# A change to a kernel

A Trainium2 kernel in Tile. Each change is traced through the code before it is run; then its result is given, and at the end why.

## The inputs

From the reference program:

~~~python
D_MODEL = 1024
BATCH = 1
SEQ = 512
DEPTH = 2
HEAD_DIM = 64
ROT_DIM = HEAD_DIM // 4
ROPE_THETA = 500000.0
A_HEADS = (D_MODEL // 2) // (2 * HEAD_DIM)
B_HEADS = (D_MODEL // 2) // HEAD_DIM
KV_LORA = D_MODEL // 4
IDX_HEADS = 4
IDX_DIM = 64
TOPK_MAX = 256
QBLOCK = 128
C_WIDTH = D_MODEL // 2
CONV_W = 3
POOL_WINDOWS = (2, 4, 8, 16)
POOL_WIDTH = D_MODEL // 2
POOL_GROUP = POOL_WIDTH // len(POOL_WINDOWS)
MEM_LEN = 256
X_HEADS = 4
X_HEAD_DIM = D_MODEL // 8
D_FF = 4 * D_MODEL
EPS = 1e-6
N_EVEN = (DEPTH + 1) // 2
N_ODD = DEPTH // 2
EVEN_SPLITS = (A_HEADS * 2 * HEAD_DIM, A_HEADS * 2 * HEAD_DIM, A_HEADS * 2 * HEAD_DIM,
               B_HEADS * HEAD_DIM, KV_LORA, IDX_HEADS * IDX_DIM, IDX_DIM, IDX_HEADS)
EVEN_IN = sum(EVEN_SPLITS)
ODD_SPLITS = (C_WIDTH, C_WIDTH, C_WIDTH, POOL_WIDTH)
ODD_IN = sum(ODD_SPLITS)
DEPTH_2 = 1
MIX_WIDTH = D_MODEL
MLSTM_WIDTH = MIX_WIDTH // 2
ATTN_WIDTH = MIX_WIDTH - MLSTM_WIDTH
MLSTM_HEADS = 4
MLSTM_QKV_BLOCK = 4
def setup_inputs(seed=0):
    out = dict(first_inputs(seed))
    for name, value in second_inputs(seed + 1).items():
        if name != "x":
            out[name + "_2"] = value
    return out
def setup_inputs(seed=0):
    import zlib
    import numpy as np
    out = dict(_drawn_inputs(seed))
    spreads = {}
    factors = {'g_xattn': 8.0,
     'g_mem': 5.953,
     'gq_x': 8.0,
     'gk_x': 8.0,
     'g_kv_b': 5.274,
     'gq_b': 8.0,
     'gk_b': 7.635,
     'g_kidx': 3.253,
     'pool_scale': 3.425,
     'b_ada_2': 6.75,
     'norm1_g_2': 8.0,
     'conv_b_2': 8.0,
     'b_igate_2': 171.256,
     'b_fgate_2': 3.873,
     'mlstm_norm_g_2': 64.0,
     'mlstm_skip_2': 8.0,
     'q_norm_g_2': 8.0,
     'k_norm_g_2': 8.0,
     'rel_bias_2': 8.0,
     'norm2_g_2': 8.0,
     'b_router_2': 22.88}
    for name, (base, spread) in spreads.items():
        noise = np.random.default_rng([zlib.crc32(name.encode()), seed]).standard_normal(out[name].shape)
        drawn = base * np.exp(spread * noise) if base else spread * noise
        out[name] = jnp.asarray(drawn.astype(out[name].dtype))
    for name, factor in factors.items():
        out[name] = (out[name] * factor).astype(out[name].dtype)
    return out
~~~

## The kernel

This version passes the check below. Parts that the changes do not touch are left out, as marked.

~~~python
import math
from collections import deque
from contextlib import ExitStack
import numpy as np
import concourse.bass as bass
import concourse.tile as tile
from concourse import mybir
from concourse._compat import with_exitstack
F32 = mybir.dt.float32
F32R = mybir.dt.float32r
BF16 = mybir.dt.bfloat16
I32 = mybir.dt.int32
# ... lines 13 to 17 left out
D = 1024
S = 512
KT = D // 128
TT = S // 128
# ... lines 22 to 41 left out
class Net:
    def __init__(self, ctx, tc, a, out, stages=STAGES, tap=None):
# ... lines 44 to 52 left out
        self.experts = self.moe() if stages == ["moe"] else iter(())
# ... lines 54 to 68 left out
    def weave(self, main, *others):
        for _ in main:
            for g in others:
                next(g, None)
            self.tick()
    def evac(self, dst, src, scale=None):
# ... lines 75 to 81 left out
        else:
            nc.scalar.activation(dst, src, AF.Copy, scale=1.0 if scale is None else scale)
    def split(self, hi, lo, src, scale=None, eng=None):
        nc = self.nc
        eng = eng or nc.vector
        nc.scalar.activation(hi, src, AF.Copy, scale=1.0 if scale is None else scale)
        h = hi.bitcast(F32)
        if scale is None:
            eng.tensor_tensor(lo, src, h, op=OP.subtract)
        else:
            eng.scalar_tensor_tensor(lo, src, scale, h, op0=OP.mult, op1=OP.subtract)
# ... lines 93 to 97 left out
    def bank(self, shape, name):
        return self.ps.tile(shape, F32, tag="mm", name=name, bufs=6)
    def small(self, shape, tag, bufs=None):
        return self.sm.tile(shape, F32, tag=tag, name=tag, bufs=bufs)
    def wload(self, ap, kt, c):
# ... lines 103 to 112 left out
        self.split(hi, lo, raw, eng=nc.gpsimd if self.lo_pool and self.wflip else nc.vector)
# ... lines 114 to 131 left out
    def proj_tok(self, xh, xl, w, n, done, tiles=TT, kt=KT, group=TT):
# ... lines 133 to 136 left out
        for g in range(0, tiles, group):
            ps = {i: self.bank([128, n], "mm_tok") for i in range(g, min(g + group, tiles))}
            for c, (wh, wl) in enumerate(ws):
                for i, p in ps.items():
                    o = slice(i * 128, (i + 1) * 128)
# ... lines 142 to 146 left out
                yield
    def proj_feat(self, xh, xl, w, m, kt=KT, n=S, order=None):
        order = order or range(kt)
        per = max(1, CH // (kt * 128))
        for c in range(0, m, per):
            g = min(per, m - c)
            wh, wl = self.wload([w[:, c * 128:(c + g) * 128]], kt, g * 128)
            for j in range(g):
                ps = self.bank([128, n], "mm_feat")
                s = slice(j * 128, (j + 1) * 128)
                for k in order:
                    self.mm3(ps, wh[:, k, s], wl[:, k, s], xh[:, k], xl[:, k], k == order[0], k == order[-1])
                yield c + j, ps
# ... lines 160 to 164 left out
    def bcast_rows(self, cols, n=TT):
        nc = self.nc
        dg = self.wk.tile([128, n, 128], F32, tag="ss", name="diag", bufs=1)
        for t in range(n):
            nc.vector.tensor_scalar(dg[:, t], self.ident, cols[:, t:t + 1], None, op0=OP.mult)
        pb = self.bank([128, n * 128], "mm_bc")
# ... lines 171 to 188 left out
    def norm(self, gcol, row=False, src=None, n=S, xh=None, xl=None, even=False):
        src = self.xT if src is None else src
# ... lines 191 to 193 left out
        ss = self.squares(src, n, lambda k: self.split(xh[:, k], xl[:, k], src[:, k], gcol[:, k:k + 1]), even)
        rs, rb = self.rms_cols(ss, n, row)
        return xh, xl, rs, rb
    def rms_cols(self, ss, n, row):
# ... lines 198 to 203 left out
        nc.vector.tensor_scalar(v, pc, 1.0 / D, EPS, op0=OP.mult, op1=OP.add)
# ... lines 205 to 213 left out
    def setup(self):
# ... lines 215 to 225 left out
        self.xT = self.res.tile([128, KT, S], F32, name="xT")
        self.par = cp.tile([128, NCOL], F32, name="par")
        nc.scalar.dma_start(self.par, a["par"])
        for k in range(0, KT, 2):
            nc.sync.dma_start(self.xT[:, k:k + 2], a["xT"][k * 128:(k + 2) * 128].rearrange("(k p) s -> p k s", p=128))
# ... lines 231 to 261 left out
    def add_x(self, m, ps):
        self.nc.vector.tensor_tensor(self.xT[:, m], self.xT[:, m], ps, op=OP.add)
# ... lines 264 to 297 left out
    def rope_gain(self, pool, nm, sin, cos):
# ... lines 299 to 301 left out
        for h in range(2):
            o = slice(8 * h, 8 * h + 8)
# ... lines 304 to 321 left out
    def head_norm(self, dst, ps, nh, e, rs, vec=False):
# ... lines 323 to 326 left out
        if not vec:
            nc.scalar.activation(dst.rearrange("p h e -> p (h e)"), ps, AF.Copy, scale=sc)
# ... lines 329 to 334 left out
    def scores(self, qT, kT, n, mask=None, mask_at=0):
        nc = self.nc
        ps = self.bank([128, n], "at_s")
        nc.tensor.matmul(ps, qT, kT, start=True, stop=True)
        if mask is not None:
            nc.tensor.matmul(ps[:, mask_at:], self.identb, mask, start=False, stop=True, skip_group_check=True)
# ... lines 341 to 353 left out
    def even_mixer(self):
        nc, a = self.nc, self.a
        with ExitStack() as c:
# ... lines 357 to 380 left out
            def ckv(i, ps):
                o = slice(i * 128, (i + 1) * 128)
# ... lines 383 to 392 left out
                nc.scalar.activation(ck.rearrange("p j c -> p (j c)"), ps[:, 0:256], AF.Copy, scale=r[:, 0:1])
                nc.scalar.activation(kk[:, 0], ps[:, 256:320], AF.Copy, scale=r[:, 1:2])
                self.rope(kk[:, 0:1], 1, *tab["g_kidx"], i)
                nc.gpsimd.tensor_copy(kk[:, 1:2], kk[:, 0:1])
                def turn():
                    pt = self.transposes([ck[:, 0], ck[:, 1], kk.rearrange("p h e -> p (h e)")])
                    for j in range(2):
                        self.split(ckT[0][:, j, o], ckT[1][:, j, o], pt[:, j], self.g("g_kv_b")[:, j:j + 1])
                    self.evac(kiT[:, o], pt[:, 2], self.g("g_kidx"))
                self.later(2, turn)
            def qi(i, ps):
                q4 = mp.tile([128, 4, 64], F32, tag="ck", name="q4", bufs=2)
                nc.scalar.activation(q4.rearrange("p h e -> p (h e)"), ps[:, 0:256], AF.Copy, scale=rs[:, i:i + 1])
# ... lines 406 to 417 left out
            def select():
                yield
                isc = [None]
                for i in range(1, TT):
                    n = (i + 1) * 128
                    acc = mp.tile([128, n], F32, name=f"isc{i}")
                    for h in range(4):
                        b = slice(64 * (h % 2), 64 * (h % 2) + 64)
# ... lines 426 to 435 left out
                    yield
                for i in range(1, TT):
                    acc = isc[i]
                    for n in range(16):
# ... lines 440 to 442 left out
                        if n % 2:
                            yield
# ... lines 445 to 463 left out
            def proj_a():
                yield from self.proj_tok(xh, xl, w[:, 0:512], 512, heads(qaT, "gq_a", True))
                self.kaT = mp.tile([128, 4, S], F32, tag="kaT", name="kaT")
                yield from self.proj_tok(xh, xl, w[:, 512:1024], 512, heads(self.kaT, "gk_a", True))
                yield from self.proj_tok(xh, xl, w[:, 1024:1536], 512, values(va, True))
            kbT = mp.tile([128, 4, S], F32, name="kbT")
            vb = mp.tile([128, TT, S], F32, name="vb")
            def proj_b():
                wkv = a["w_kv_up_b"][0]
                yield from self.proj_tok(*ckT, wkv[:, 0:512], 512, heads(kbT, "gk_b", False), kt=2, group=1)
                yield from self.proj_tok(*ckT, wkv[:, 512:1024], 512, values(vb, False), kt=2, group=1)
                self.qbT = mp.tile([128, 4, S], F32, tag="e8", name="qbT")
                yield from self.proj_tok(xh, xl, w[:, 1536:2048], 512, heads(self.qbT, "gq_b", True), group=2)
            def attn_a():
                def norm_a(h, po, r0):
                    oa = self.wk.tile([128, TT, 128], F32, tag="hd", name="oa", bufs=4)
                    nc.scalar.activation(oa, po, AF.Copy)
# ... lines 481 to 490 left out
                    def turn():
                        pt = self.transposes([oa[:, t] for t in range(TT)])
                        self.split(yh[:, h], yl[:, h], pt.rearrange("p t c -> p (t c)"), self.g("g_sub_a"))
                    self.later(3, turn)
                def mix(h, i, po, r0, sums, p):
# ... lines 496 to 503 left out
                    def out():
                        for k in range(i + 1):
                            nc.tensor.matmul(po[:, i], PT[:, k], va[:, k, h * 128:(h + 1) * 128],
                                             start=k == 0, stop=k == i, skip_group_check=True)
                        if i == TT - 1:
                            norm_a(h, po, r0)
                    self.later(1, out)
                kaT = self.kaT
                for h in range(4):
                    po = self.bank([128, TT, 128], "mm_o")
                    r0 = self.small([128, TT], "a_r0")
                    for i in range(TT):
# ... lines 516 to 518 left out
                        for m in range(2):
                            b = slice(64 * m, 64 * m + 64)
                            ps = self.scores(qaT[b, h, i * 128:n], kaT[b, h, 0:n], n, self.caus, i * 128)
                            p.append(self.exp_rows(ps, n, sums[:, m:m + 1]))
                        self.later(1, lambda u=(h, i, po, r0, sums, p): mix(*u))
                        yield
            def attn_b():
                qbT = self.qbT
                for hp in range(4):
                    po = self.bank([128, S], "mm_o")
                    for i in range(TT):
                        n = (i + 1) * 128
                        P = []
                        for m in range(2):
                            b = slice(64 * m, 64 * m + 64)
# ... lines 534 to 536 left out
                        self.later(1, lambda u=(hp, i, po, P): mix_b(*u))
                        yield
            def mix_b(hp, i, po, P):
                n = (i + 1) * 128
                PT = []
                for m, (p, sums) in enumerate(P):
                    rr = self.small([128, 1], "b_r")
                    nc.vector.reciprocal(rr, sums)
                    if m:
                        nc.scalar.activation(p, p, AF.Copy, scale=rr)
# ... lines 547 to 549 left out
                def out():
                    for k in range(i + 1):
                        for m in range(2):
                            e = (2 * hp + m) * 64
                            nc.tensor.matmul(po[64 * m:64 * m + 64, i * 128:n], vb[:, k, e:e + 64], PT[m][:, k],
                                             start=k == 0, stop=k == i, skip_group_check=True)
                    if i == TT - 1:
                        self.split(yh[:, 4 + hp], yl[:, 4 + hp], po)
# ... lines 558 to 561 left out
            yh = self.xs.tile([128, KT, S], F32R, tag="xh", name="yh")
            yl = self.xs.tile([128, KT, S], F32R, tag="xl", name="yl")
            for j, _ in enumerate(pb):
                next(steps, None)
                if j < 8 or j % 2:
                    next(aa, None)
# ... lines 568 to 571 left out
            fill = iter(())
# ... lines 573 to 578 left out
            for m, ps in self.proj_feat(yh, yl, a["w_out_e"][0], KT):
                self.add_x(m, ps)
    def mem_kv(self, l, pool, tags):
# ... lines 582 to 591 left out
        yield
# ... lines 593 to 599 left out
        yield from self.proj_tok(mh, ml, a["wkv_x"][l][:, 0:512], 512, keys, tiles=2)
        yield from self.proj_tok(mh, ml, a["wkv_x"][l][:, 512:1024], 512,
                                 lambda i, ps: self.evac(v[:, i], ps, rs[:, i:i + 1]), tiles=2)
    def cross(self, l):
        nc, a = self.nc, self.a
        with ExitStack() as c:
# ... lines 606 to 613 left out
            fill = iter(())
# ... lines 615 to 618 left out
            yh = mp.tile([128, 4, S], F32R, name="yxh")
            yl = mp.tile([128, 4, S], F32R, name="yxl")
            def attend(i):
                o = slice(i * 128, (i + 1) * 128)
                po = self.bank([128, 4, 128], "mm_o")
                for hp in range(2):
                    ps = self.bank([128, 2, 256], "at_x")
# ... lines 626 to 638 left out
                    def turn(p=p, hp=hp):
                        PT = self.rows_T(p.rearrange("p m k -> p (m k)"), 4)
                        def out():
                            for m in range(2):
                                e = (2 * hp + m) * 128
                                for k in range(2):
                                    nc.tensor.matmul(po[:, 2 * hp + m], v[:, k, e:e + 128], PT[:, 2 * m + k],
                                                     start=k == 0, stop=k == 1, skip_group_check=True)
                            if hp == 1:
                                self.split(yh[:, :, o], yl[:, :, o], po)
# ... lines 649 to 659 left out
            while self.due:
                next(fill, None)
# ... lines 662 to 665 left out
            for m, ps in self.proj_feat(yh, yl, a["wo_x"][l], KT, kt=4):
# ... lines 667 to 669 left out
    def mlp(self, l):
        nc, a = self.nc, self.a
        G = 4
        with self.tc.tile_pool(name=f"mlp{l}", bufs=2) as hp, ExitStack() as c:
            self.lo_pool = False
            fill = iter(())
# ... lines 676 to 678 left out
            for f in range(0, 32, G):
                hh = hp.tile([128, G, S], F32R, tag="hh", name="hh")
                hl = hp.tile([128, G, S], F32R, tag="hl", name="hl")
                for j, ps in self.proj_feat(xh, xl, a["w_up"][l][:, f * 128:(f + G) * 128], G):
# ... lines 683 to 686 left out
                    self.split(hh[:, j], hl[:, j], u)
                for m, ps in self.proj_feat(hh, hl, a["w_down"][l][f * 128:(f + G) * 128], KT, kt=G):
                    self.add_x(m, ps)
                    if m % 2:
                        next(fill, None)
# ... lines 692 to 694 left out
    def odd_mixer(self):
        nc, a = self.nc, self.a
        with self.tc.tile_pool(name="mix1", bufs=2) as mp:
# ... lines 698 to 702 left out
            yh = mp.tile([128, KT, S], F32R, name="yh1", bufs=1)
            yl = mp.tile([128, KT, S], F32R, name="yl1", bufs=1)
# ... lines 705 to 708 left out
            for g in range(4):
# ... lines 710 to 723 left out
                def pooled(g=g, p=p):
                    ps = self.bank([128, S], "mm_p")
                    nc.tensor.matmul(ps, wpool[:, g], p, start=True, stop=True)
                    self.split(yh[:, 4 + g], yl[:, 4 + g], ps, self.g("pool_scale")[:, g:g + 1])
# ... lines 728 to 730 left out
            for c in range(4):
# ... lines 732 to 745 left out
                self.split(yh[:, c], yl[:, c], g2)
            self.drain()
            for m, ps in self.proj_feat(yh, yl, a["w_out_o"][0], KT):
                self.add_x(m, ps)
    def modulation(self, mp):
# ... lines 751 to 757 left out
        for g in range(3):
            ps = self.bank([128, 512], "mm_ada")
            for k in range(KT):
                wt = mp.tile([128, 2048], F32, tag="wada", name="wada", bufs=2)
                nc.sync.dma_start(wt, a["w_ada_2"][0, k * 128:(k + 1) * 128, g * 2048:(g + 1) * 2048])
                for j in range(4):
                    nc.tensor.matmul(ps[32 * j:32 * j + 1], cT[:, k:k + 1], wt[:, j * 512:(j + 1) * 512],
                                     start=k == 0, stop=k == KT - 1, skip_group_check=True,
                                     tile_position=(0, 32 * j))
                yield
# ... lines 768 to 770 left out
            yield
            pm = self.ps.tile([128, 16], F32, tag="tp", name="tp_m")
            for j in range(16):
                nc.tensor.matmul(pm[:, j:j + 1], row[:, j * 128:(j + 1) * 128], self.ones[0:1, 0:1],
                                 start=True, stop=True, skip_group_check=True)
            o = slice(16 * g, 16 * g + 16)
            nc.vector.tensor_tensor(mod[:, o], pm, self.g("b_ada_2")[:, o], op=OP.add)
    def norm_mod(self, gcol, i):
# ... lines 779 to 782 left out
        ss = self.squares(self.xT)
# ... lines 784 to 786 left out
        for k in range(KT):
            t = self.wk.tile([128, S], F32, tag="sq", name="nm")
            nc.scalar.activation(t, self.xT[:, k], AF.Copy, scale=gs[:, k:k + 1])
# ... lines 790 to 794 left out
    def mixer2(self):
# ... lines 796 to 801 left out
        with ExitStack() as c:
# ... lines 803 to 806 left out
            with tc.tile_pool(name="bias", bufs=1) as bp:
# ... lines 808 to 813 left out
                for j in range(2):
                    ps = self.bank([8, 512], "mm_b")
# ... lines 816 to 829 left out
            def part(off, nh, first):
                def done(i, ps):
                    o = slice(i * 128, (i + 1) * 128)
# ... lines 833 to 856 left out
            def tok():
                for c0, n, off, nh, first in ((1424, 384, 0, 6, 6), (1808, 384, 0, 4, 12), (2192, 384, 0, 0, 16)):
                    yield from self.proj_tok(xh, xl, w[:, c0:c0 + n], n, part(off, nh, first))
            self.weave(self.proj_tok(xh, xl, w[:, 1024:1424], 400, part(16, 6, 0)))
            cell = self.mlstm(mp, lp, gt, xm, og)
            prep = iter(lambda: next(cell), False)
            next(prep)
            nc.vector.memset(xm[:, :, 0:2], 0.0)
            nc.vector.memset(xm[:, :, 2 + S:], 0.0)
            for m, ps in self.proj_feat(xh, xl, w[:, 0:1024], 8):
# ... lines 867 to 870 left out
                next(prep, None)
# ... lines 872 to 878 left out
            yh = self.y = self.xs.tile([128, KT, S], F32R, tag="xh", name="yh"), \
                self.xs.tile([128, KT, S], F32R, tag="xl", name="yl")
            self.at = c2.enter_context(tc.tile_pool(name="mix2a", bufs=2))
            dil = self.dilated(qT, kT, v, tbd)
            for n in range(29):
                next(cell)
                if n % 5 in (0, 2, 4):
                    next(dil, None)
# ... lines 887 to 892 left out
            for _ in cell:
                next(proj)
# ... lines 895 to 898 left out
        for r in proj:
            if r:
                m, ps = r
                nc.vector.scalar_tensor_tensor(self.xT[:, m], ps, self.mod[:, 16 + m:17 + m], self.xT[:, m],
                                               op0=OP.mult, op1=OP.add)
                next(self.experts, None)
    def proj_late(self, xh, xl, w, m, early, late, group=4):
# ... lines 906 to 909 left out
        for c in range(m):
            ws[c] = self.wload([w[:, c * 128:(c + 1) * 128]], KT, 128)
            ps[c] = self.bank([128, S], "mm_feat")
            for j in range(0, len(early), 3):
                part(c, early[j:j + 3])
                if c < group:
                    yield None
            if c >= group - 1:
                for d in range(0 if c == group - 1 else c, c + 1):
                    part(d, late)
                    yield d, ps[d]
    def mlstm(self, mp, lp, gt, xm, og):
        nc, a = self.nc, self.a
        E = lp.tile([128, 3, 4, 4], F32, name="E")
        for j, nm in enumerate(("w_q_blk_2", "w_k_blk_2", "w_v_blk_2")):
            nc.scalar.dma_start(E[:, j], a[nm][0].rearrange("(c b) i j -> (b i) c j", c=4))
# ... lines 926 to 957 left out
        yield True
        for j in range(3):
            for h in range(4):
                nc.vector.tensor_tensor(bd[:, j, h].rearrange("p (b j) -> p b j", j=4),
                                        E[:, j, h, None].to_broadcast([128, 32, 4]),
                                        bm[:, :, None].to_broadcast([128, 32, 4]), op=OP.mult)
        yield True
# ... lines 965 to 989 left out
        yield True
# ... lines 991 to 995 left out
        for d in range(2):
            conv(1 + d)
            pb = self.bank([4, S], "mm_rb")
            pa = self.bank([4, S], "mm_ra")
            for t in range(TT):
                o = slice(t * 128, (t + 1) * 128)
                nc.tensor.matmul(pb[:, o], lf[:, d, t], tri[:, d], start=True, stop=True, skip_group_check=True)
                nc.tensor.matmul(pa[:, o], ig[:, d, t], self.ident, start=True, stop=False, skip_group_check=True)
                nc.tensor.matmul(pa[:, o], nlf[:, d, t], tri[:, d], start=False, stop=True, skip_group_check=True)
            for n in range(TT):
                t = n if d == 0 else TT - 1 - n
                o = slice(t * 128, (t + 1) * 128)
                rev = slice(None) if d == 0 else slice(None, None, -1)
# ... lines 1009 to 1013 left out
            yield True
        em = lp.tile([128, 2, TT, 4], F32, name="em")
        def columns():
            pm = self.ps.tile([128, 2, TT, 4], F32, tag="tp", name="tp_m")
            for d in range(2):
                for t in range(TT):
                    nc.tensor.matmul(pm[:, d, t], mr[:, d, t * 128:(t + 1) * 128], self.ident[0:4, 0:4],
                                     start=True, stop=True, skip_group_check=True)
# ... lines 1022 to 1026 left out
        yield True
        vm = lp.tile([128, TT, 4, 129], F32, name="vm")
        nc.vector.memset(vm[:, :, :, 128:129], 1.0)
        for t in range(TT):
            ps = self.bank([128, 4, 128], "mm_v")
# ... lines 1032 to 1035 left out
            yield t < TT - 1
        yh, yl = self.y
        def head(h):
            nm = lp.tile([128, 2, S], F32, tag="nm", name="nmr", bufs=2)
            for d in range(2):
                ps = self.bank([128, S], "mm_nm")
# ... lines 1042 to 1045 left out
            for j, dst, sc in ((0, q, None), (1, k, 128 ** -0.5)):
                ps = self.bank([128, S], "mm_bd")
# ... lines 1048 to 1051 left out
        yield False
        for h in range(4):
# ... lines 1054 to 1057 left out
            def blocks(j, h=h, nm=nm, q=q, k=k, P=P):
                ps = self.bank([128, S], "at_g")
# ... lines 1060 to 1075 left out
            def read(t, h=h, P=P, hm=hm, ss=ss):
                po = self.bank([128, 2, 129], "mm_lo")
                for d in range(2):
                    js = range(t, TT) if d else range(t + 1)
                    for j in js:
                        b = t if d else t + 1
                        nc.tensor.matmul(po[:, d], P[:, j, b * 128:(b + 1) * 128], vm[:, j, h], start=j == js[0],
                                         stop=j == js[-1], skip_group_check=True)
                dn = self.sm.tile([128, 2], F32, tag="ml_d", name="ml_d")
                nc.scalar.activation(dn, po[:, :, 128], AF.Abs)
                nc.vector.tensor_tensor(dn, dn, em[:, :, t, h], op=OP.max)
                nc.vector.reciprocal(dn, dn)
                nc.scalar.activation(hm[:, t], po[:, 0, 0:128], AF.Copy, scale=dn[:, 0:1])
                nc.vector.scalar_tensor_tensor(hm[:, t], po[:, 1, 0:128], dn[:, 1:2], hm[:, t],
# ... lines 1090 to 1092 left out
            def finish(h=h, hm=hm, ss=ss):
# ... lines 1094 to 1097 left out
                def turn():
                    pt = self.transposes([hm[:, t] for t in range(TT)])
                    y = self.wk.tile([128, S], F32, tag="hd", name="ym", bufs=4)
                    nc.scalar.activation(y, xc[:, h], AF.Copy, scale=self.g("mlstm_skip_2")[:, h:h + 1])
# ... lines 1102 to 1104 left out
                    self.split(yh[:, h], yl[:, h], y)
                self.later(2, turn)
            for j in range(TT):
                blocks(j)
                yield False
            if h < 3:
                ready = head(h + 1)
            yield False
            for t in range(TT):
# ... lines 1114 to 1116 left out
                yield False
    def dilated(self, qT, kT, v, tbd):
        nc, at = self.nc, self.at
        yh, yl = self.y
        d = tbd[:]
        tr = {}
        for hp in range(4):
# ... lines 1124 to 1127 left out
            po = self.bank([128, S], "mm_o")
            def out(hp, i, PT, po):
                for k in range(TT):
                    for m in range(2):
                        e = (2 * hp + m) * 64
                        nc.tensor.matmul(po[64 * m:64 * m + 64, i * 128:(i + 1) * 128], v[:, k, e:e + 64], PT[m][:, k],
                                         start=k == 0, stop=k == TT - 1, skip_group_check=True)
                if i == TT - 1:
                    back = lambda y: y.rearrange("p (t c) -> p t c", c=128)[:, :, ::-1]
                    self.split(yh[:, 4 + hp].rearrange("p (t c) -> p t c", c=128),
                               yl[:, 4 + hp].rearrange("p (t c) -> p t c", c=128), back(po))
            def turns(hp, i, p, po):
                PT = [self.rows_T(x, TT) for x in p]
                self.later(1, lambda: out(hp, i, PT, po))
            for i in range(TT):
                o = slice(i * 128, (i + 1) * 128)
                s = slice(384 - i * 128, 896 - i * 128)
# ... lines 1145 to 1147 left out
                for m in range(2):
                    b = slice(64 * m, 64 * m + 64)
                    ps = self.bank([128, S], "at_d")
# ... lines 1151 to 1159 left out
                nc.scalar.activation(p[1], p[1], AF.Copy, scale=rr[:, 1:2])
                self.later(3, lambda u=(hp, i, p, po): turns(*u))
                yield
    def moe(self):
        nc, a, tc, ctx = self.nc, self.a, self.tc, self.ctx
        E, CAP, NW = 16, 64, (11, 1, 3)
        if self.mod is None:
            with tc.tile_pool(name="mod", bufs=1) as p:
                for _ in self.modulation(p):
                    pass
        pool = lambda name, n, **k: ctx.enter_context(tc.tile_pool(name=name, bufs=n, **k))
        mo = pool("moe", 1)
        wpool = [pool("expw", NW[0])]
        sh, sc = self.mod[:, 24:32], self.mod[:, 32:40]
        gs = mo.tile([128, KT], F32, name="gs2")
        nc.vector.scalar_tensor_tensor(gs, sc, 1.0, self.g("norm2_g_2"), op0=OP.add, op1=OP.mult)
        wr = mo.tile([128, KT, E], F32, name="wr_r")
        nc.scalar.dma_start(wr, a["w_router_2"][0].rearrange("(k p) e -> p k e", p=128))
        wg = mo.tile([128, KT, 32], F32, name="wr_g")
        nc.vector.memset(wg, 0.0)
        nc.vector.tensor_tensor(wg[:, :, 0:E], wr, gs[:, :, None].to_broadcast([128, KT, E]), op=OP.mult)
        nc.vector.tensor_tensor(wr, wr, sh[:, :, None].to_broadcast([128, KT, E]), op=OP.mult)
        pb = self.bank([128, KT * E], "mm_rb")
        nc.tensor.matmul(pb, self.ones, wr.rearrange("p k e -> p (k e)"), start=True, stop=True)
        bias = mo.tile([128, E], F32, name="rbias")
        nc.vector.tensor_reduce(bias, pb.rearrange("p (k e) -> p e k", k=KT), axis=AX.X, op=OP.add)
        nc.vector.tensor_tensor(bias, bias, self.r("b_router_2"), op=OP.add)
        io = mo.tile([128, CAP], F32, name="io")
        nc.gpsimd.iota(io, pattern=[[1, CAP]], base=1, channel_multiplier=0, allow_small_or_imprecise_dtypes=True)
        self.log_exp()
        yield
        pl = self.bank([128, S], "mm_r")
        ss = self.wk.tile([128, S], F32, tag="ss", name="ss", bufs=1)
        for k in range(KT):
            self.square(ss, self.xT[:, k], k)
            yield
        for k in range(KT):
            j = k % 4
            nc.tensor.matmul(pl[32 * j:32 * j + 32], wg[:, k], self.xT[:, k], start=k < 4, stop=k >= 4,
                             skip_group_check=True, tile_position=(0, 32 * j))
        rs, _ = self.rms_cols(ss, S, False)
        self.dense.close()
        ep = pool("exp", 2, side="right")
        wpool.append(pool("expwb", NW[1], side="right"))
        early = ctx.enter_context(ExitStack())
        wpool.append(early.enter_context(tc.tile_pool(name="expwc", bufs=NW[2], side="right")))
        raw = ep.tile([128, S], F32, tag="hid", name="lraw")
        nc.vector.tensor_copy(raw, pl)
        pt = self.transposes([raw[:, t * 128:(t + 1) * 128] for t in range(TT)])
        lg = mo.tile([128, TT, E], F32, name="lg")
        nc.vector.tensor_reduce(lg, pt.rearrange("p t (j e) -> p t e j", j=4)[:, :, 0:E], axis=AX.X, op=OP.add)
        nc.vector.tensor_tensor(lg, lg, rs[:, :, None].to_broadcast([128, TT, E]), op=OP.mult)
        nc.vector.tensor_tensor(lg, lg, bias[:, None].to_broadcast([128, TT, E]), op=OP.add)
        mx = mo.tile([128, TT], F32, name="lmx")
        nc.vector.tensor_reduce(mx, lg, axis=AX.X, op=OP.max)
        nc.vector.tensor_tensor(lg, lg, mx[:, :, None].to_broadcast([128, TT, E]), op=OP.subtract)
        nc.scalar.activation(lg, lg, AF.Exp)
        nc.vector.tensor_reduce(mx, lg, axis=AX.X, op=OP.add)
        nc.vector.reciprocal(mx, mx)
        aff = mo.tile([128, TT, E], F32, name="aff")
        nc.vector.tensor_tensor(aff, lg, mx[:, :, None].to_broadcast([128, TT, E]), op=OP.mult)
        pt = self.bank([E, S], "mm_a")
        for t in range(TT):
            nc.tensor.transpose(pt[:, t * 128:(t + 1) * 128], aff[:, t], self.ident)
        wq = ep.tile([128, 2, S], F32, tag="hT", name="wa")
        wa, q = wq[0:E, 0], wq[0:E, 1]
        nc.vector.tensor_copy(wa, pt)
        for _ in range(CAP // 8):
            m8 = self.small([E, 8], "m8")
            nc.vector.max(out=m8, in_=wa)
            nc.vector.match_replace(out=wa, in_to_replace=m8, in_values=wa, imm_value=-1.0)
        nc.vector.tensor_scalar(wa, wa, 0.0, None, op0=OP.is_lt)
        nc.vector.tensor_tensor_scan(q, wa, wa, 0.0, OP.add, OP.max)
        nc.vector.tensor_tensor(q, q, wa, op=OP.mult)
        pt = self.bank([128, TT, E], "mm_k")
        for t in range(TT):
            nc.tensor.transpose(pt[:, t], q[:, t * 128:(t + 1) * 128], self.ident[:E, :E])
        qt = mo.tile([128, TT, E], F32, name="qt")
        nc.vector.tensor_copy(qt, pt)
        hh = self.xs.tile([128, TT, D], F32R, tag="xh", name="hh2")
        hl = self.xs.tile([128, TT, D], F32R, tag="xl", name="hl2")
        for t in range(TT):
            for k in range(0, KT, 4):
                pt = self.transposes([self.xT[:, k + j, t * 128:(t + 1) * 128] for j in range(4)])
                pt = pt.rearrange("p j c -> p (j c)")
                raw = ep.tile([128, 512], F32, tag="hid", name="raw")
                o = slice(k * 128, (k + 4) * 128)
# ... lines 1247 to 1254 stand in the diff
            Gf = G.rearrange("p t e s -> p t (e s)")
            for k in range(KT):
                ps = self.bank([128, 256], "mm_g")
                c1 = slice(k * 128, (k + 1) * 128)
                for t in range(TT):
                    nc.tensor.matmul(ps, hh[:, t, c1], Gf[:, t], start=t == 0, stop=False)
                    nc.tensor.matmul(ps, hl[:, t, c1], Gf[:, t], start=False, stop=t == TT - 1)
                if k % 2:
# ... lines 1263 to 1270 stand in the diff
                nc.tensor.matmul(pg, Gf[:, t, sp], aff[:, t, 2 * p:2 * p + 2], start=t == 0, stop=t == TT - 1)
            gate = mo.tile([128, 1], F32, tag="gate", name="gate")
            for h in range(2):
                o = slice(64 * h, 64 * h + 64)
                nc.vector.tensor_copy(gate[o], pg[o, h:h + 1])
# ... lines 1276 to 1296 stand in the diff
                ps = [self.bank([128, 512], "mm_e") for _ in range(2)]
                for k in range(0, KT, 2):
# ... lines 1299 to 1304 stand in the diff
                            nc.tensor.matmul(ps[i][0:64], cur[:, k + j, sl], wg[:, j, s], start=k + j == 0,
                                             stop=k + j == KT - 1, skip_group_check=True)
                            nc.tensor.matmul(ps[i][64:128], cur[:, k + j, sl], wu[:, j, s], start=k + j == 0,
                                             stop=k + j == KT - 1, skip_group_check=True)
                for i in range(2):
                    hid = ep.tile([128, 512], F32, tag="hid", name="hid")
                    nc.scalar.activation(hid[64:128], ps[i][0:64], AF.Silu)
                    nc.vector.tensor_tensor(hid[64:128], hid[64:128], ps[i][64:128], op=OP.mult)
                    pt = self.ps.tile([128, 4, CAP], F32, tag="tp", name="tp_h")
                    for j in range(4):
                        nc.tensor.transpose(pt[:, j], hid[64:128, j * 128:(j + 1) * 128], self.ident[64:128, 64:128])
                    self.evac(hT[:, f // 128 + 4 * i:f // 128 + 4 * i + 4], pt)
            if e == 0:
# ... lines 1318 to 1350 stand in the diff
                      ("mix1", self.odd_mixer), ("xa1", lambda: self.cross(1)), ("mlp1", lambda: self.mlp(1)),
                      ("mix2", self.mixer2), ("moe", lambda: deque(self.experts, 0))):
            if st in self.stages:
                f()
                self.tap("x_" + st, self.xT)
def bucket_table():
    half, exact = 16, 8
    t = np.zeros((33, 1024), np.float32)
    for c in range(1023):
        d = c - 511
        n = abs(d)
        if n < exact:
            b = n
        else:
            r = np.log(np.float32(n) / np.float32(exact)) / np.float32(math.log(1024 / exact))
            b = min(exact + int(np.float32(r) * np.float32(half - exact)), half - 1)
        t[b + (half if d > 0 else 0), c] = 1.0
        m = (n <= 64) + (d % 4 == 0 and n <= 256) + (d % 16 == 0 and n <= 1024)
        t[32, c] = math.log(m) if m else NEG
    return t
CONSTS = {
    "c_ident": np.eye(128, dtype=np.float32),
    "c_inv": np.array([[1.0, 0.1939227432012558, 0.03760603070259094, 0.007292664609849453, 0.0014142135623842478,
                        0.00027424818836152554, 5.3182957344688475e-05, 1.0313385246263351e-05]], np.float32),
    "c_cnt": np.array([[1.0 / min(t + 1, w) for t in range(16)] for w in (2, 4, 8, 16)], np.float32),
    "c_bucket": bucket_table(),
    "c_bd": np.repeat(np.eye(32, dtype=np.float32), 4, axis=0),
}
def layout(inputs):
    f = lambda nm: np.asarray(inputs[nm] if nm in inputs else CONSTS[nm])
    rows = []
    for nm, n in COLS:
        v = f(nm).reshape(-1)
        rows.append(np.concatenate([v, v] if nm in TWICE else [v]).reshape(n, 128))
    out = {
        "par": np.concatenate(rows).T,
        "row": np.concatenate([f(nm).reshape(-1)[:n] for nm, n in ROWS])[None],
        "lam": np.concatenate([f(nm).reshape(-1) for nm in LAM])[None],
        "xT": f("x")[0].T,
        "memT": f("mem")[0].T,
        "pos": f("positions").reshape(TT, 128).T,
    }
    used = {nm for nm, _ in COLS + ROWS} | set(LAM) | {"x", "mem", "positions"}
    out.update((nm, f(nm)) for nm in (*inputs, *CONSTS) if nm not in used)
    return {nm: np.ascontiguousarray(v) for nm, v in out.items()}
@with_exitstack
def tile_net(ctx, tc, a, out, **kw):
    Net(ctx, tc, a, out, **kw).run()
def kernel(**inputs):
    import concourse.bacc as _bacc
    from concourse.bass_utils import run_bass_kernel_spmd as _run
    nc = _bacc.Bacc("TRN2", target_bir_lowering=False, num_devices=1)
    arrays, aps = {}, {}
    for name, x in layout(inputs).items():
        arrays[f"in_{name}_dram"] = x
        aps[name] = nc.dram_tensor(f"in_{name}_dram", x.shape, mybir.dt.from_np(x.dtype), kind="ExternalInput").ap()
    out = nc.dram_tensor("out_0_dram", (D, S), F32, kind="ExternalOutput").ap()
    with tile.TileContext(nc) as tc:
        tile_net(tc, aps, out)
    r = _run(nc, [arrays], core_ids=[0])
    return np.ascontiguousarray(r.results[0]["out_0_dram"].T)[None]
~~~

## The check

Each version is built for the chip and then run in the instruction-level simulator with its race detector on. The run must end, and the outputs must be finite and agree with the reference within bounds. A version can fail by a data race, a semaphore race, a deadlock, NaN or inf, wrong values, a read of memory that it has not written, or a refusal by the build. The simulator fills memory that was never written with NaN and refuses most reads of bytes that still belong to an earlier tile. Tile gives a tile its slot at its first write; tiles of one tag take their slots in the order in which the code first writes them, while other ready work may be reordered; a deadlock over slots is found when the kernel is built.

## Change 1, to the kernel above

~~~diff
--- before.py
+++ after.py
@@ -1247,8 +1247,7 @@
                 nc.scalar.activation(raw, pt, AF.Copy, scale=rs[:, t:t + 1])
                 nc.scalar.activation(hh[:, t, o], pt, AF.Copy, scale=rs[:, t:t + 1])
                 nc.gpsimd.tensor_tensor(hl[:, t, o], raw, hh[:, t, o].bitcast(F32), op=OP.subtract)
-        def gather(b, xg):
-            G = ep.tile([128, TT, 4, CAP], F32R, tag="G", name="G")
+        def gather(b, xg, G):
             for t in range(TT):
                 nc.vector.tensor_tensor(G[:, t], qt[:, t, 4 * b:4 * b + 4, None].to_broadcast([128, 4, CAP]),
                                         io[:, None].to_broadcast([128, 4, CAP]), op=OP.is_equal)
@@ -1263,8 +1262,9 @@
                     nc.scalar.activation(xg[:, k], ps, AF.Identity, scale=gs[:, k:k + 1], bias=sh[:, k:k + 1])
                 else:
                     nc.vector.tensor_scalar(xg[:, k], ps, gs[:, k:k + 1], sh[:, k:k + 1], op0=OP.mult, op1=OP.add)
-            return Gf.bitcast(F32)
+                    yield
         def slots(p, Gf):
+            Gf = Gf.rearrange("p t e s -> p t (e s)").bitcast(F32)
             sp = slice(p % 2 * 128, (p % 2 + 1) * 128)
             pg = self.ps.tile([128, 2], F32, tag="tp", name="tp_g")
             for t in range(TT):
@@ -1276,21 +1276,25 @@
             GT = ep2.tile([128, S], F32R, tag="GT", name="GT", bufs=2)
             self.evac(GT, self.transposes([Gf[:, t, sp] for t in range(TT)]).rearrange("p j c -> p (j c)"))
             return gate, GT
-        n = 0
+        count = iter(range(E * 24))
         def weight(ap, rows, cols):
-            nonlocal n
-            m = n if n < sum(NW) else (n - sum(NW)) % sum(NW[:2])
-            n += 1
+            m = next(count)
+            m = m if m < sum(NW) else (m - sum(NW)) % sum(NW[:2])
             pool = wpool[sum(m >= sum(NW[:j]) for j in (1, 2))]
             t = pool.tile([128, rows, cols], F32, tag="w", name="we")
             nc.sync.dma_start(t, ap.rearrange("(k p) f -> p k f", p=128))
             return t
-        xg = ep.tile([128, KT, 256], F32, tag="xg", name="xg", bufs=1)
-        Gf = gather(0, xg)
+        def block(b, pool):
+            nonlocal xg, G, parts
+            xg = pool.tile([128, KT, 256], F32, tag="xg", name="xg", bufs=1)
+            G = ep.tile([128, TT, 4, CAP], F32R, tag="G", name="G")
+            parts = gather(b, xg, G)
+        xg = G = parts = None
+        block(0, ep)
         for e in range(E):
             p, b = e // 2, slice(64 * (e % 2), 64 * (e % 2) + 64)
             if e % 4 == 0:
-                cur, cG = xg, Gf
+                cur, cG = xg, G
             sl = slice(e % 4 * CAP, (e % 4 + 1) * CAP)
             hT = ep.tile([128, 16, CAP], F32, tag="hT", name="hT")
             for f in range(0, 2048, 1024):
@@ -1299,6 +1303,7 @@
                     r = slice(k * 128, (k + 2) * 128)
                     wg = weight(a["w_gate_2"][0, e][r, f:f + 1024], 2, 1024)
                     wu = weight(a["w_up_2"][0, e][r, f:f + 1024], 2, 1024)
+                    next(parts, None)
                     for j in range(2):
                         for i in range(2):
                             s = slice(i * 512, (i + 1) * 512)
@@ -1318,33 +1323,37 @@
                 early.close()
                 ep2 = pool("exp2", 1, side="right")
             if e % 4 == 1 and e < 12:
-                xg = (ep if e == 5 else ep2).tile([128, KT, 256], F32, tag="xg", name="xg", bufs=1)
-                Gf = gather(e // 4 + 1, xg)
+                block(e // 4 + 1, ep if e == 5 else ep2)
             if e % 2 == 0:
                 gate, GT = slots(p, cG)
                 y = ep2.tile([128, D], F32, tag="y", name="y")
-            po = self.bank([128, 512], "mm_d")
-            for f in range(0, 16, 2):
-                wd = weight(a["w_down_2"][0, e][f * 128:(f + 2) * 128], 2, D)
-                for j in range(2):
-                    for i in range(2):
-                        nc.tensor.matmul(po[64 * i:64 * i + 64], hT[:, f + j], wd[:, j, i * 512:(i + 1) * 512],
-                                         start=f + j == 0, stop=f + j == 15, skip_group_check=True)
-            for i in range(2):
-                nc.scalar.activation(y[b, i * 512:(i + 1) * 512], po[64 * i:64 * i + 64], AF.Copy)
-            if e % 2:
-                yh = ep2.tile([128, D], F32R, tag="yh", name="yeh")
-                yl = ep2.tile([128, D], F32R, tag="yl", name="yel")
-                self.split(yh, yl, y, gate)
-                for m in range(KT):
-                    o = slice(m * 128, (m + 1) * 128)
+            cols = [slice(0, D)] if e < E - 1 else [slice(0, D // 2), slice(D // 2, D)]
+            for c in cols:
+                n = c.stop - c.start
+                po = self.bank([128, n // 2], "mm_d")
+                for f in range(0, 16, 2048 // n):
+                    wd = weight(a["w_down_2"][0, e][f * 128:f * 128 + 2048 // n * 128, c], 2048 // n, n)
+                    for j in range(2048 // n):
+                        for i in range(2):
+                            nc.tensor.matmul(po[64 * i:64 * i + 64], hT[:, f + j], wd[:, j, i * n // 2:(i + 1) * n // 2],
+                                             start=f + j == 0, stop=f + j == 15, skip_group_check=True)
+                for i in range(2):
+                    nc.scalar.activation(y[b, c.start + i * n // 2:c.start + (i + 1) * n // 2],
+                                         po[64 * i:64 * i + 64], AF.Copy)
+                if e % 2 == 0:
+                    continue
+                yh = ep2.tile([128, n], F32R, tag="yh", name="yeh")
+                yl = ep2.tile([128, n], F32R, tag="yl", name="yel")
+                self.split(yh, yl, y[:, c], gate)
+                for m in range(c.start // 128, c.stop // 128):
+                    o = slice(m * 128 - c.start, (m + 1) * 128 - c.start)
                     ps = self.bank([128, S], "mm_y")
                     nc.tensor.matmul(ps, yh[:, o], GT, start=True, stop=False)
                     nc.tensor.matmul(ps, yl[:, o], GT, start=False, stop=True)
                     nc.vector.scalar_tensor_tensor(self.xT[:, m], ps, self.mod[:, 40 + m:41 + m], self.xT[:, m],
                                                    op0=OP.mult, op1=OP.add)
                     if e == E - 1:
-                        nc.sync.dma_start(self.out[m * 128:(m + 1) * 128], self.xT[:, m])
+                        (nc.scalar if m % 2 else nc.sync).dma_start(self.out[m * 128:(m + 1) * 128], self.xT[:, m])
     def run(self):
         self.setup()
         for st, f in (("mix0", self.even_mixer), ("xa0", lambda: self.cross(0)), ("mlp0", lambda: self.mlp(0)),
~~~

### Trace

1. The diff, hunk by hunk.
   - `gather` takes `G` as an argument, no longer allocates it, and gains a `yield`; it touches tags G, xg and the PSUM tag mm (`mm_g`).
   - `slots` now does the rearrange and the bitcast to F32 itself.
   - `weight` counts with `iter(range(E * 24))` instead of `nonlocal n`.
   - `block` allocates xg and G and makes the generator `parts`; `block(0, ep)` replaces the immediate gather.
   - The gate/up loop gains `next(parts, None)` after its two weight loads.
   - At e = 1, 5 and 9, `block(...)` replaces allocation plus gather.
   - The down projection is split by `cols`; for e = 15 there are two halves with weight tiles [128, 4, 512] and yh/yl of 512 columns.
   - Output DMAs alternate between the scalar and sync queues.

2. `slots` receives the tile `G` as `cG`. `Gf.rearrange("p t e s -> p t (e s)").bitcast(F32)` gives [128, 4, 256], the same view that the old `return Gf.bitcast(F32)` gave. Inside `gather`, `Gf = G.rearrange(...)` keeps F32R for the matmuls. The shapes agree.

3. Names. `block` declares `nonlocal xg, G, parts`, and all three are bound in `moe` by `xg = G = parts = None`. The generator receives xg and G by value at creation, so a later rebind does not redirect it. `n` is no longer nonlocal in `weight`, so the new local `n = c.stop - c.start` cannot disturb the count.

4. Weight count. Per expert, gate/up makes 2 × 4 × 2 = 16 calls. The down part for e < 15 makes 8 calls. For e = 15, two halves with `range(0, 16, 4)` make 2 × 4 = 8. The total is 16 × 24 = 384, so `next(count)` is never exhausted. Tile bytes are 2 × 1024 × 4 = 8192 per partition, against 4 × 512 × 4 = 8192 for the halves. The slot size is unchanged.

5. Where does `yield` sit in `gather`? The printed line is `if k % 2:` at 16 spaces, with the scalar activation under it. Then come `else:` at 16 and `nc.vector.tensor_scalar(xg[:, k], ...)` at 20. The added `yield` has 20 spaces too. It therefore belongs to the else branch and runs after even k only: k = 0, 2, 4, 6.

6. Generator advances, by hand.
   - next 1: G is written for t = 0..3, then the k = 0 matmuls, then xg[:, 0]; yield.
   - next 2: xg[:, 1] on ScalarE, xg[:, 2] on VectorE; yield.
   - next 3: xg[:, 3], xg[:, 4]; yield.
   - next 4: xg[:, 5], xg[:, 6]; yield.
   - next 5: xg[:, 7]; end.

7. Consumer at e = 0. Before the loop, `block(0, ep)` only creates the generator, so no instruction of it is traced. `cur, cG = xg, G` binds the empty tiles. The trip f = 0, k = 0 loads wg and wu, then runs `next(parts, None)`, which is next 1. The loop `for j in range(2)` follows, with matmuls whose stationary operand is `cur[:, k + j, sl]`.
   - j = 0 reads xg[:, 0], which is written.
   - j = 1 reads xg[:, 1, 0:64]. Its only writer, the activation at gather k = 1, is traced in next 2, one trip later.

8. Could some other line have filled xg[:, 1] before that read? This xg comes from `pool.tile([128, KT, 256], F32, tag="xg", ...)` with bufs=1 in `ep`, and is the first tile of that tag there. No printed memset touches it. The old call `Gf = gather(0, xg)`, which ran all eight k before the expert loop, is removed. Tile derives dependencies from accesses already traced, so a write traced later becomes a write-after-read successor of the matmul, not its predecessor. Nothing closes this suspicion.

9. Remaining trips at e = 0, f = 0.
   - k = 2, after next 2: xg[:, 2] is written, xg[:, 3] is not.
   - k = 4, after next 3: xg[:, 4] is written, xg[:, 5] is not.
   - k = 6, after next 4: xg[:, 6] is written, xg[:, 7] is not.

   Every odd slice is read one advance too early. In the f = 1024 pass, next 5 writes xg[:, 7] first, so all slices are there. The fault lies in the first half of expert 0's hidden columns.

10. Later blocks. `block(1, ep2)` is called at e = 1 after its gate/up loops. Expert 2 calls `next` eight times, five of which exhaust the generator, and `cur` switches only at e = 4. Blocks 2 and 3 finish in e = 6 and e = 10 in the same way. Those reads are safe.

11. Slots of G (ep, 2 buffers). G0 is last read by `slots(1, cG)` at e = 2. G2 is first written at e = 6, while `cG` is G1. G3 is first written at e = 10, after G1's last read at e = 6. The slots rotate without a cycle. For xg in `ep`, the block 2 tile is first written at e = 6, after the last read of block 0 at e = 3. In `ep2`, block 3 is written at e = 10, after block 1 ends at e = 7.

12. PSUM. A gather part takes a bank of tag mm with 6 buffers while two `mm_e` banks are open. Each `mm_g` bank is evacuated in the same part, so rotation leaves room: at most two gather banks come between a pair's allocation and its evacuation per trip, and each one that rotates is already read out.

13. Last expert. For c = slice(512, 1024), n = 512 and po is [128, 256]. The columns `wd[:, j, i * 256:(i + 1) * 256]` land at y columns 512 + 256i. The offset of m = 4 in yh is 0, and of m = 7 it is 384. yh is 512 wide, so this is in bounds. The scalar and sync queues both issue plain DMAs, and Tile makes each wait for the VectorE update of `xT[:, m]`.

14. Weighing. The only fault found is certain on every schedule: the moe matmul reads at e = 0, k = 0, j = 1 take bytes of xg[:, 1] that no instruction has written under this tile. Those bytes are either untouched or left by an earlier tile, since `self.dense.close()` released space before `ep` was opened. NaN in the output or finite wrong values could only come after that read. The forecast is a refused read of unwritten or stale memory.

Verdict before the run: it reads memory that it has not written, or goes out of bounds (chance of passing: 3 in 100).

### Result

The version read memory that it had not written, or went out of bounds.

~~~text
RuntimeError: Attempt to read data for sbuf tensor xg_14099 (id: 2205) accessed memory that's potentially conflicting with
  - ss_13771 (line 1192, id: 2157)
~~~

## Trying a fix

Step 7 found this fault: xg_14099 is block 0's tile, read at xg[:, 1] before its write. ss_13771, whose line 1192 is the `tag="ss"` tile of `moe`, is the earlier owner that step 14 expected. A yield after each odd k also mends step 9's slices.

~~~diff
--- before.py
+++ after.py
@@ -1261,7 +1261,7 @@
                 if k % 2:
                     nc.scalar.activation(xg[:, k], ps, AF.Identity, scale=gs[:, k:k + 1], bias=sh[:, k:k + 1])
+                    yield
                 else:
                     nc.vector.tensor_scalar(xg[:, k], ps, gs[:, k:k + 1], sh[:, k:k + 1], op0=OP.mult, op1=OP.add)
-                    yield
         def slots(p, Gf):
             Gf = Gf.rearrange("p t e s -> p t (e s)").bitcast(F32)
~~~

Each advance now writes slices 2n and 2n + 1, exactly the pair that the same trip of expert 0 reads; four advances fill all eight. Later blocks still finish during experts 2, 6 and 10. A part takes two `mm_g` banks beside two `mm_e` banks, four of six, and no tile is added. The remaining risk is a second fault in the split last expert, whose shapes and offsets agree on recount. Chance of passing: 91 in 100.

The patched version passed the check.

The run confirms that the pause after each odd k ends the refusal and that no second fault shows; the patched version was not run on a chip. The patch cures the fault: both slices are written before their trip's matmuls. It gives up no part of the change, and the gather stays spread over expert 0's trips. "the earlier owner that step 14 expected" is too strong: step 14 left "either untouched or left by an earlier tile" open.

## Why change 1 failed

The rule comes from the check: most reads of bytes that still belong to an earlier tile are refused, this matmul's among them. Before the change, `Gf = gather(0, xg)` ran all eight k before the expert loop, so every slice was written before its first read.

A chip would be harmed too. The matmul is traced before the writer, so nothing makes it wait for that write, and it would multiply stale bytes (not run).

The trace in hindsight. The forecast was right. Steps 5 to 8 decided it: the placing of the `yield`, the advances by hand, and the missing writer of `xg[:, 1]`. Step 12 is false where it says "at most two gather banks come between a pair's allocation and its evacuation per trip": a pair is evacuated only after four trips, and in expert 0's first pass 1 + 2 + 2 + 2 = 7 `mm_g` banks come between its `bank` calls and its evacuation. The pair takes its slots at its first write, after the first advance, so the last six of the seven share the four slots that `bufs=6` leaves; the patched version draws eight, also six of them after that write, and passes. The message settles what step 14 left open: the bytes belonged to an earlier tile. That `self.dense.close()` freed them rests on left-out lines and is likely.

To carry over. When a computation that ran whole is turned into a generator advanced inside its consumer's loop, count what each advance has written at the `yield` against every index the consumer reads before the next advance.
